# A change to a kernel

A Trainium2 kernel in raw Bass. Each change is traced through the code before it is run; then its result is given, and at the end why.

## The inputs

From the reference program:

~~~python
D_MODEL = 1024
BATCH = 1
SEQ = 128
DEPTH = 2
DEC_BATCH = 1
DEC_SEQ = 512
PAST_LEN = 256
GRID_W = 64
N_EVEN = (DEPTH + 1) // 2
N_ODD = DEPTH // 2
MIX_W = D_MODEL
HALF_W = MIX_W // 2
H_A = 4
DV_A = HALF_W // H_A
DK_A = DV_A // 2
GATE_RANK = 16
GLA_TAU = 16.0
GLA_CHUNK = 64
HD_B = 128
H_B = HALF_W // HD_B
KV_B = H_B // 2
HY_W = HALF_W
FILT_EMB = 33
FILT_BANDS = (FILT_EMB - 1) // 2
FILT_HID = 64
HY_MIN_DECAY = math.log(1e-2) / 1.5
HY_MAX_DECAY = math.log(1e-2) / 0.3
H_D = 4
V_D = HALF_W // H_D
NOPE_D = V_D
ROPE_D = NOPE_D // 2
Q_RANK = D_MODEL // 4
KV_RANK = D_MODEL // 8
FFN_H = -(-8 * D_MODEL // (3 * 256)) * 256
ROPE_THETA = 10000.0
Q_BLOCK = 128
EPS = 1e-6
EVEN_SIZES = [H_A * DK_A, H_A * DK_A, H_A * DV_A, H_A * DV_A, GATE_RANK, GATE_RANK, H_B * HD_B, KV_B * HD_B, KV_B * HD_B]
EVEN_SPLITS = [int(s) for s in np.cumsum(EVEN_SIZES)[:-1]]
IN_EVEN = sum(EVEN_SIZES)
ODD_SIZES = [3 * HY_W, Q_RANK, KV_RANK, ROPE_D]
IN_ODD = sum(ODD_SIZES)
~~~

The reference program's inputs, by name, type and shape:

~~~text
x_prompt: float32 [1, 128, 1024]
x_sample: float32 [1, 512, 1024]
state_gla_fwd: float32 [1, 1, 4, 64, 128]
state_gla_bwd: float32 [1, 1, 4, 64, 128]
cache_gqa_k: float32 [1, 1, 256, 2, 128]
cache_gqa_v: float32 [1, 1, 256, 2, 128]
cache_mla_ckv: float32 [1, 1, 256, 128]
cache_mla_kpe: float32 [1, 1, 256, 64]
c: float32 [1, 1024]
c_ctx: float32 [1024]
w_mod: float32 [2, 1024, 6144]
b_mod: float32 [2, 6144]
w_in_even: float32 [1, 1024, 2592]
w_gla_gate_f: float32 [1, 16, 256]
b_gla_gate_f: float32 [1, 256]
w_gla_gate_b: float32 [1, 16, 256]
b_gla_gate_b: float32 [1, 256]
g_gla_norm: float32 [1, 128]
g_gqa_q: float32 [1, 128]
g_gqa_k: float32 [1, 128]
w_out_even: float32 [1, 1024, 1024]
w_in_odd: float32 [1, 1024, 1984]
w_hy_conv: float32 [1, 3, 1536]
b_hy_conv: float32 [1, 1536]
hy_skip: float32 [1, 512]
w_filt1: float32 [1, 33, 64]
b_filt1: float32 [1, 64]
filt_freq: float32 [1, 64]
w_filt2: float32 [1, 64, 64]
b_filt2: float32 [1, 64]
w_filt3: float32 [1, 64, 1024]
g_mla_q: float32 [1, 256]
w_mla_qb: float32 [1, 256, 768]
g_mla_kv: float32 [1, 128]
w_mla_kvb: float32 [1, 128, 1024]
w_out_odd: float32 [1, 1024, 1024]
w_ffn_in: float32 [2, 1024, 5632]
w_ffn_out: float32 [2, 2816, 1024]
g_final: float32 [1024]
~~~

## The kernel

This version passes the check below. Parts that the changes do not touch are left out, as marked.

~~~python
from contextlib import ExitStack
import math
import numpy as np
import concourse.bass as bass
from concourse import mybir
F32 = mybir.dt.float32
F32R = mybir.dt.float32r
I8 = mybir.dt.int8
ACT = mybir.ActivationFunctionType
ALU = mybir.AluOpType
AX = mybir.AxisListType
P = 128
D = 1024
KD = D // P
# ... lines 15 to 112 left out
def build_program(nc, i_, o_):
    ctx = ExitStack()
    with ctx:
# ... lines 116 to 143 left out
        ssq = sb("ssq", [P, T])
        sq = sb("sq", [P, 2, T])
        tmp = sb("tmp", [P, 2, T])
        hbuf = sb("hbuf", [P, 4, T], at=sb_at["sq"])
# ... lines 148 to 210 left out
        cum = sb("cum", [P, 2, HP, T], at=sb_at["sq"])
# ... lines 212 to 232 left out
        nrs = [sb(f"nrs{a}", [P, T], at=sb_at[("zz", "ssq")[a]]) for a in range(2)]
# ... lines 234 to 262 left out
        x1c = sb("x1c", [P, 4, UW], at=sb_at["ssq"])
# ... lines 264 to 271 left out
        idftp = sb("idftp", [P, 2, LP], at=sb_at["ssq"])
# ... lines 273 to 302 left out
        first.gact = sb("gate_0", [P, T], at=sb_at["sq"])
        first.hidf = sb("hidden_0", [P, T], at=sb_at["sq"] + 4 * T)
# ... lines 305 to 349 left out
        s_const = sem("constants_loaded")
# ... lines 351 to 359 left out
        sq_ready = sem("square_ready")
        ssq_added = sem("square_added")
        ssq_sum = sem("squares_summed")
# ... lines 363 to 437 left out
        pool_step = sem("pool_step")
# ... lines 439 to 453 left out
        gv_ok = sem("gated_values")
# ... lines 455 to 461 left out
        y_mm = sem("inverse_multiplied")
# ... lines 463 to 497 left out
        U_OUT, U_FFN, Q_FFN = (U_OUT0, U_OUT1), (U_FFN0, U_FFN1), (1, 3)
# ... lines 499 to 593 left out
        def _(sp):
# ... lines 595 to 748 left out
            sp.dma_start(dft2[:, :, :], i_["c_dft"].rearrange("(t p) f -> p t f", p=P)).then_inc(mask_ld, 16)
            sp.wait_ge(unit_done, U_OUT1)
            sp.dma_start(wkvb[:, :], i_["w_mla_kvb"][0]).then_inc(f_w, 16)
            for k in range(2):
                heads = i_["w_mla_qb"][0, k * P:(k + 1) * P].rearrange("p (h c) -> p h c", h=H_D)
                sp.dma_start(wqb[:, k, 0:512].rearrange("p (h c) -> p h c", h=H_D), heads[:, :, 0:P]).then_inc(f_w, 16)
                sp.dma_start(wqb[:, k, 512:768].rearrange("p (h c) -> p h c", h=H_D), heads[:, :, P:P + ROPE]
                             ).then_inc(f_w, 16)
            sp.dma_start(rope2[:, :, :], i_["c_rope"][:, 2:4]).then_inc(f_w, 16)
            sp.dma_start(idft[:, :, :], i_["c_idft"].rearrange("(t p) f -> p t f", p=P)).then_inc(s_const, 16)
            sp.wait_ge(gv_ok, 4)
            sp.dma_start(idftp[:, :, :], i_["c_idft_p"].rearrange("(t p) f -> p t f", p=P)).then_inc(s_const, 16)
            sp.wait_ge(l_oc, 1)
            sp.dma_start(o_[6][0, 0], ckout[:, 0:P]).then_inc(out_st, 16)
            sp.dma_start(o_[7][0, 0], ckout[:, P:P + ROPE]).then_inc(out_st, 16)
            sp.wait_ge(y_mm, 4)
            first_out_loads(U_OUT1, i_["w_out_odd"][0])
            sp.wait_ge(at_lo, 2 * NJ)
            out_loads(U_OUT1, i_["w_out_odd"][0], range(2, 4))
            fast_in_load(NF)
            out_loads(U_OUT1, i_["w_out_odd"][0], range(4, KD))
            fast_loads(1)
            sp.wait_ge(p_dn, out_p[-1])
            sp.dma_start(gain[:, :], i_["g_final"].rearrange("(a d) -> a d", a=1).to_broadcast([P, D])).then_inc(s_vec, 16)
            for t in range(3):
                sp.wait_ge(fin_d[0], t + 1)
                sp.dma_start(o_[1][0, t * P:(t + 1) * P], yout[:, t, :]).then_inc(out_st, 16)
            for h in range(2):
                cols = slice(h * D // 2, (h + 1) * D // 2)
                sp.wait_ge(fin_d[0], 3 + h + 1)
                sp.dma_start(o_[1][0, 3 * P:4 * P, cols], yout[:, 3, cols]).then_inc(out_st, 16)
                sp.wait_ge(fin_d[1], h + 1)
                sp.dma_start(o_[0][0, :, cols], yout[:, 4, cols]).then_inc(out_st, 16)
            sp.wait_ge(out_st, 16 * (8 + 7))
        @block.gpsimd
        def _(pool):
            pool.memset(vrow[:, :], 0.0)
            pool.memset(brow[:, :], 0.0).then_inc(s_zero, 1)
            pool.memset(epst[:, :], EPS)
            pool.memset(ones[:, :], 1.0).then_inc(s_ones, 1)
            pool.memset(sc[:, :, :], 0.0).then_inc(s_ones, 1)
            pool.memset(wgate[:, :, :], 0.0).then_inc(s_zero, 1)
            pool.memset(scanm[:, :, :], 1.0).then_inc(s_ones, 1)
            pool.wait_ge(s_ones, 3)
            pool.memset(scanm[:, :, :].rearrange("p g (c t) -> p (g c) t", t=P)[:, :, 0:1], 0.0).then_inc(s_ones, 1)
            n_step = [0]
            def after(ins):
                n_step[0] += 1
                ins.then_inc(pool_step, 1)
                pool.wait_ge(pool_step, n_step[0])
            def level_diff(r):
                h = LEVELS[r]
                if r >= 3:
                    pool.wait_ge(sc_mm, 3 * (r - 2))
                blocks = HP * T // (2 * h)
                for side, dst in enumerate((lvl_q[r % 3], lvl_k[r % 3])):
                    if side and h == 1:
                        continue
                    if side and r == 1:
                        pool.wait_ge(n_ss, 6)
                    for e in range(2):
                        d = 1 - e if side == 0 else e
                        v = cum[:, d].rearrange("p g (b t) -> p (g b) t", t=2 * h)
                        edge = h - 1 if d == 0 else h
                        ins = pool.tensor_tensor(
                            dst.rearrange("p g (b t) -> p (g b) t", t=2 * h)[:, :, e * h:e * h + h],
                            v[:, :, e * h:e * h + h], v[:, :, edge:edge + 1].to_broadcast([P, blocks, h]), ALU.subtract)
                ins.then_inc(lvl_d, 1)
            pool.wait_ge(cum_ok, 1)
            pool.wait_ge(w_lo, N_EVEN_U)
            level_diff(0)
            level_diff(1)
            pool.wait_ge(unit_done, N_EVEN_U - 1)
            level_diff(2)
            level_diff(3)
            for r in range(4, len(LEVELS)):
                level_diff(r)
            pool.wait_ge(unit_done, N_EVEN_U)
            for d in range(2):
                v = cum[:, d].rearrange("p g (c t) -> p (g c) t", t=P)
# ... lines 829 to 834 stand in the diff
            pool.memset(kpz[:, :, :], 0.0).then_inc(s_zero, 1)
            pool.wait_ge(g_in, 48)
            for g, fold, flip in ((gcos, gfold[:, 0], False), (gsin, gfold[:, 1], True)):
                for i, (e, o) in enumerate(((0, 1), (2, 3))):
                    a, b = (g[:, o], g[:, e]) if flip else (g[:, e], g[:, o])
                    pool.tensor_tensor(fold if i == 0 else g[:, 1], a, b, ALU.subtract)
                    pool.tensor_tensor(g[:, e], g[:, e], g[:, o], ALU.add).then_inc(g_ok, 1)
                    if i == 0:
                        pool.wait_ge(g_ok, 3 if flip else 1)
            pool.wait_ge(u_ev, 2)
            pool.tensor_tensor(tp4[:, 0], specp[:, 0], gp[:, 0], ALU.mult)
            pool.tensor_tensor(tp4[:, 1], specp[:, 1], gp[:, 1], ALU.mult)
            pool.tensor_tensor(tp4[:, 2], specp[:, 0], gp[:, 1], ALU.mult)
# ... lines 848 to 853 stand in the diff
                if n:
                    pe.wait_ge(f_sin, 1)
                else:
                    pe.wait_ge(f_ld, 16 * 5)
                w, src = (wf1, zf) if n == 0 else (wf2, farg)
                pe.matmul(pm[0:64, 0:LS], w[:, :], src[:, 0:LS], start=True, stop=True)
                pe.matmul(pt[0:64, 0:LP], w[:, :], src[:, LS:T], start=True, stop=True).then_inc(f_mm, 1)
            def filter_project(t):
                if t >= 2:
                    pe.wait_ge(f_fr, t - 1)
                elif t == 0:
                    pe.wait_ge(f_w, 16 * 4)
                    pe.wait_ge(f_sin, 2)
                for a in range(2):
                    ins = pe.matmul(banks[FILTER_BANKS[t][a]], farg[:, t * P:(t + 1) * P], wf3[:, a * HY:(a + 1) * HY],
                                    start=True, stop=True)
                ins.then_inc(f_pr, 1)
            def filter_spectrum(n):
                if n >= 8:
                    pe.wait_ge(g_ev, n - 5)
                pe.wait_ge(f_ok, 2 if n < 4 else 4 if n < 8 else TT)
                b = banks[SPECTRUM_BANKS[n]]
                if n < 8:
                    kind, i, odd = n // 2 % 2, n % 2, n // 4
                    cols = slice(kind * 256 + i * P, kind * 256 + i * P + P)
                    for t in (2 * odd, 2 * odd + 1):
                        ins = pe.matmul(b, dft[:, t, cols], (hsum, hdif)[kind][:, t], start=t % 2 == 0, stop=t % 2 == 1)
                else:
                    ins = pe.matmul(b, dftp[:, (n - 8) * LP:(n - 7) * LP], (hsum, hdif)[n - 8][:, 4], start=True, stop=True)
                ins.then_inc(g_mm, 1)
            def mod_mm(n, w=None):
                s, loaded = mod_slot(n)
                u = n % MOD_GROUP
                pe.wait_ge(m_w[s], loaded)
                if u == 0:
                    pe.wait_ge(m_row, n // MOD_GROUP)
                for kk in range(2):
                    for j in range(4):
                        k = 2 * j + kk
                        ins = pe.matmul(pm[32 * j:32 * j + 32, 0:256], mod_window(n, k),
                                        (w or modw[s])[:, k * 256:(k + 1) * 256], start=u == 0 and kk == 0,
                                        stop=u == MOD_GROUP - 1 and kk == 1)
                ins.then_inc(m_mm, 1)
            def mod_tr(group):
                pe.wait_ge(m_row, group + 1)
                pe.wait_ge(m_red, group)
                for b in range(2):
                    ins = pe.transpose(pt[:, b * P:(b + 1) * P], modrow[:, b * P:(b + 1) * P], ident[:, :])
                ins.then_inc(m_t, 1)
            def norm_sum(q):
                pe.wait_ge(ssq_added, KD * (q + 1))
                a, b = (pm, pt) if q else (ub[:, 0], ub[:, 1])
                pe.matmul(a[:, 0:T1], ones[:, :], ssq[:, 0:T1], start=True, stop=True)
                pe.matmul(b[:, 0:T2], ones[:, :], ssq[:, T1:T], start=True, stop=True).then_inc(ssq_sum, 1)
            def first_mm(n):
                pe.wait_ge(m_first[n], 16)
                if n == 0:
                    pe.wait_ge(sc_ready, 1)
                for kk in range(2):
                    for j in range(4):
                        k = 2 * j + kk
                        ins = pe.matmul(ua[32 * j:32 * j + 32, 2, 0:256], mod_window(n, k),
                                        mod_first[n][:, k * 256:(k + 1) * 256], start=n == 0 and kk == 0,
                                        stop=n == MOD_FIRST - 1 and kk == 1)
                ins.then_inc(m_mm, 1)
            def first_tr():
                pe.wait_ge(m_row, 1)
                pe.wait_ge(vec_c, 1)
                for b in range(2):
                    ins = pe.transpose(ub[:, 2, b * P:(b + 1) * P], modrow[:, b * P:(b + 1) * P], ident[:, :])
                ins.then_inc(m_t, 1)
            filter_layer(0)
            pe.wait_ge(s_vec, 16 * 4)
            pe.transpose(ua[:, 2, 0:16], crow[:, :], ident[0:16, 0:16])
            pe.transpose(ub[:, 2, 0:P], brow[:, :], ident[:, :]).then_inc(vec_t, 1)
            for k in range(KD):
                if k >= 2:
                    pe.wait_ge(xt_c, k - 1)
                for t in range(TT):
                    if k == 0:
# ... lines 934 to 1288 left out
            def product(f, name, k0=0, k1=4):
# ... lines 1290 to 1300 left out
                for k in range(k0, k1):
                    if f % NF == 0:
                        if name in ("P2", "P6"):
                            pe.wait_ge(x_lo, KD * (f // NF) + 2 * k + (1 if name == "P2" else 2))
                        else:
                            pe.wait_ge(h_lo, KD * Q_FFN[f // NF] + k + (1 if name in ("P1", "P5") else 5))
# ... lines 1307 to 1314 left out
            def fast_in_unit(f):
# ... lines 1316 to 1340 left out
                if f % NF == 0:
                    norm_sum(Q_FFN[f // NF])
# ... lines 1343 to 1409 left out
            def latent_sum(m):
# ... lines 1411 to 1414 left out
                for dst, t0, t1 in ((pm, 0, T1), (pt, T1, T)):
                    for j in range(last + 1):
                        ins = pe.matmul(dst[:, 0:t1 - t0], ones[:, :], sq[:, j, t0:t1], start=j == 0, stop=j == last)
# ... lines 1418 to 1506 left out
            for c in range(4):
# ... lines 1508 to 1522 left out
                ins.then_inc(y_mm, 1)
# ... lines 1524 to 1530 left out
        def _(act):
            n_step = [0]
            def after(ins):
                n_step[0] += 1
                ins.then_inc(act_step, 1)
                act.wait_ge(act_step, n_step[0])
            def inv_sqrt(dst, parts):
                for cols, src in parts:
                    ins = act.activation(dst[:, cols], src, ACT.Ln, bias=epst[:, :])
                after(ins)
# ... lines 1541 to 1561 left out
            def square(q, n):
                if KD * q + n >= 2:
                    act.wait_ge(ssq_added, KD * q + n - 1)
                act.activation(sq[:, n % 2], x[:, n], ACT.Square, scale=D ** -0.5).then_inc(sq_ready, 1)
# ... lines 1566 to 1581 left out
            def norm_scale(q):
                act.wait_ge(ssq_sum, q + 1)
# ... lines 1584 to 1643 left out
            for n, (c0, w) in enumerate(EVEN_COLS):
# ... lines 1645 to 1656 left out
                if n == MOD_AT:
                    act.wait_ge(gate_x, 4)
                    flat = lambda t: t[:, :, :, :].rearrange("p a g t -> p (a g t)")
                    after(act.activation(flat(lgb), flat(lga), ACT.Abs))
                    after(act.activation(flat(lgb), flat(lgb), ACT.Exp, scale=-1.0))
# ... lines 1662 to 1809 left out
            def result_squares(m):
                act.wait_ge(xt_t, KD + m + 1)
                for e, t in enumerate(LAST_TILES[m // KD]):
                    ins = act.activation(sq[:, m % 2, e * P:(e + 1) * P], (pm, pt)[m % 2][:, e * P:(e + 1) * P], ACT.Square,
# ... lines 1814 to 1847 left out
            def x_tile(layer, n):
                b, k, q = fast[layer], n % 4, Q_FFN[layer]
# ... lines 1850 to 1881 left out
                act.wait_ge(ssq_added, KD * q + n - 1)
                act.activation(sq[:, n % 2], x[:, n], ACT.Square, scale=D ** -0.5).then_inc(sq_ready, 1)
# ... lines 1884 to 1920 left out
            def fast_in(e, f):
# ... lines 1922 to 1928 left out
                if f % NF == 0:
                    snapped(f, 1)
                    snapped(f, 2)
                    norm_scale(Q_FFN[f // NF])
# ... lines 1933 to 1961 left out
            def fast_out_next(e):
                hidden_last(e)
                for n in range(KD):
# ... lines 1965 to 1968 left out
                    act.wait_ge(ssq_added, 2 * KD + n - 1)
                    act.activation(sq[:, n % 2], x[:, n], ACT.Square, scale=D ** -0.5).then_inc(sq_ready, 1)
# ... lines 1971 to 1994 left out
            def latent_scale(m):
                act.wait_ge(u_shift, (CQ_U, CKV_U)[m] + 1)
                if m == 0:
                    for j in range(2):
                        act.activation(sq[:, j], cq[:, j], ACT.Square, scale=(2 * P) ** -0.5).then_inc(l_sq, 1)
                else:
                    act.activation(sq[:, 0], ckv[:, PAST:NKEY], ACT.Square, scale=P ** -0.5).then_inc(l_sq, 1)
# ... lines 2002 to 2090 left out
        def _(dve):
            n_step = [0]
            def after(ins):
                n_step[0] += 1
                ins.then_inc(dve_step, 1)
                dve.wait_ge(dve_step, n_step[0])
            def add_square(q, n):
                dve.wait_ge(sq_ready, KD * q + n + 1)
                if n == 0:
                    dve.tensor_copy(ssq[:, :], sq[:, 0]).then_inc(ssq_added, 1)
                else:
                    dve.wait_ge(ssq_added, KD * q + n)
                    dve.tensor_tensor(ssq[:, :], ssq[:, :], sq[:, n % 2], ALU.add).then_inc(ssq_added, 1)
            TWO_PI = (6.28125, 0.00193500518798828125, 2 * math.pi - 6.28125 - 0.00193500518798828125)
            ROUND = 12582912.0
            def filter_argument(n):
# ... lines 2107 to 2111 left out
                after(dve.tensor_scalar(farg[:, LS:T], pt[0:64, 0:LP], b, fr, ALU.add, ALU.mult))
                after(dve.tensor_scalar(fk[:, :], farg[:, :], 1.0 / (2 * math.pi), ROUND, ALU.mult, ALU.add))
                after(dve.tensor_scalar(fk[:, :], fk[:, :], ROUND, None, ALU.subtract))
                for part in TWO_PI:
                    after(dve.scalar_tensor_tensor(farg[:, :], fk[:, :], -part, farg[:, :], ALU.mult, ALU.add))
# ... lines 2117 to 2131 left out
            def filter_combine(t):
# ... lines 2133 to 2138 left out
                if t in (0, TT - 1):
                    after(dve.memset(ffb[0:1, 1, :], 0.0))
# ... lines 2141 to 2165 left out
            def mod_finish(layer, m0, m1):
# ... lines 2167 to 2171 left out
                after(ins)
                for at in (SCALE, SCALE + 24):
                    if 2 * m0 <= at < 2 * m1:
                        m_ = mod[:, layer, at:at + 8]
                        after(dve.tensor_scalar(m_, m_, 1.0, None, ALU.add))
# ... lines 2177 to 2203 left out
            def decays():
                dve.wait_ge(gate_l, 1)
                flat = lambda t: t[:, :, :, :].rearrange("p a g t -> p (a g t)")
                after(dve.scalar_tensor_tensor(flat(lga), flat(lga), 0.0, flat(lgb), ALU.min, ALU.subtract))
# ... lines 2208 to 2212 left out
                after(ins)
            def decays_back():
                tiles = lambda t: t.rearrange("p g (c t) -> p (g c) t", t=P)
                c1 = tiles(cum[:, 1])
                after(dve.tensor_tensor(tiles(lga[:, 1]), tiles(lga[:, 1]), c1, ALU.subtract))
                after(dve.tensor_tensor(tiles(lgb[:, 1]), tiles(lga[:, 1]),
                                        c1[:, :, P - 1:P].to_broadcast([P, HP * TT, P]), ALU.add))
                dve.tensor_copy(cum[:, 1], lgb[:, 1]).then_inc(cum_ok, 1)
            def head_rotate(k):
# ... lines 2222 to 2230 left out
                after(dve.tensor_tensor(t[:, :, 0:LS], t[:, :, 0:LS], rope[:, 0:1, :].to_broadcast([P, HP, LS]), ALU.mult))
                for a in range(2):
                    ins = dve.tensor_tensor(t[:, a, 0:LS], t[:, a, 0:LS], rot[a][:, :], ALU.add)
                after(ins)
# ... lines 2235 to 2342 left out
            def attention(layer, scale, dst, u_out):
                J = NJ * layer
                def maximum(n):
# ... lines 2346 to 2352 left out
                    after(dve.tensor_reduce(amax[:, c], src, AX.X, ALU.max))
# ... lines 2354 to 2401 left out
            def add_tile(q, n):
                dve.wait_ge(sq_ready, KD * q + n + 1)
                dve.wait_ge(ssq_added, KD * q + n)
                dve.tensor_tensor(ssq[:, :], ssq[:, :], sq[:, n % 2], ALU.add).then_inc(ssq_added, 1)
            def squares_begin(q):
                dve.wait_ge(ssq_sum, q)
                after(dve.memset(ssq[:, :], 0.0))
# ... lines 2409 to 2425 left out
                dve.wait_ge(g_hi, g + 1)
                w = 512 if group == 3 else 1024
                src = quarter(q, 0, 1024) if group == 0 else quarter(q + 1, 512, 1024) if group == 3 else fast[f // NF].wsum[:, :]
                dve.tensor_tensor(ring(wlo, g, w), src, ring(whi, g, w).bitcast(F32), ALU.subtract).then_inc(g_lo, 1)
            def out_rest(e, m):
                dve.wait_ge(g_hi, out_g[e] + m + 1)
                dve.tensor_tensor(out_place(e, m, 1), quarter(out_q[e] + m, 0, GROUP[e] * P),
                                  out_place(e, m, 0).bitcast(F32), ALU.subtract).then_inc(g_lo, 1)
            def weight_sum(f, n):
                q, wsum = in_q[f], fast[f // NF].wsum
                if n == 0:
                    if f % NF:
                        dve.wait_ge(g_lo, in_g[f - 1] + 3)
                    dve.wait_ge(q_ld[(q + 1) % 4], 16 * ((q + 1) // 4) + 32)
                    dve.tensor_tensor(wsum[:, 0:512], quarter(q + 1, 0, 512), quarter(q + 1, 512, 1024), ALU.add
                                      ).then_inc(g_sum, 1)
                elif n == 1:
                    dve.wait_ge(q_ld[q % 4], 16 * (q // 4) + 32)
                    dve.wait_ge(g_sum, 4 * f + 1)
                    dve.tensor_tensor(wsum[:, 512:1024], wsum[:, 0:512], quarter(q, 0, 512), ALU.subtract
                                      ).then_inc(g_sum, 1)
                elif n == 2:
                    dve.wait_ge(g_lo, in_g[f] + 2)
                    dve.tensor_tensor(wsum[:, 512:1024], quarter(q, 512, 1024), wsum[:, 512:1024], ALU.subtract
                                      ).then_inc(g_sum, 1)
                else:
                    dve.tensor_tensor(wsum[:, 0:512], quarter(q, 0, 512), quarter(q + 1, 0, 512), ALU.subtract
                                      ).then_inc(g_sum, 1)
            def x_shifts(layer):
                b = fast[layer]
                c = lambda at: mod[:, layer, 24 + at:24 + at + 4, :]
                dve.tensor_scalar(b.negscale[:, :, :], mod[:, layer, 24 + SCALE:24 + SCALE + KD, :], -1.0, None, ALU.mult)
                dve.tensor_copy(b.shifts[:, :, 0], c(SHIFT + 4))
                dve.tensor_tensor(b.shifts[:, :, 1], c(SHIFT + 4), c(SHIFT), ALU.subtract)
                dve.tensor_scalar(b.shifts[:, :, 2], c(SHIFT), 0.0, None, ALU.mult)
                after(dve.tensor_scalar(b.xa_lo[:, :, 1, 0:2], c(SHIFT), 0.0, None, ALU.mult))
            def x_tile(layer, n):
                b, k, q = fast[layer], n % 4, Q_FFN[layer]
                xmix, neg = b.xmix, b.negscale
                scale = lambda m, v=0: mod[:, layer, 24 + SCALE + m, v:v + 1]
                shift = mod[:, layer, 24 + SHIFT + n, :]
                x_ = x[:, n, 0:LH]
                e = 2 + LS - LH
                high = KD * (1 if layer == 0 else 5) + (2 * n if n < 4 else 4 * n - 8)
                parts = 12 * layer + (n if n < 4 else 2 * n - 4)
                dve.wait_ge(hmod, KD * (layer + 1) + n + 1)
                if n:
                    dve.wait_ge(h_lo, KD * q + n)
                hi, lo = (b.xa_hi[:, k, 0], b.xa_lo[:, k, 0]) if n < 4 else (b.xb_hi[k][:, :], b.xb_lo[k][:, :])
                if n < 4:
                    dve.scalar_tensor_tensor(xmix[:, 1, 2:HW], x_, neg[:, n, 0:1], xmix[:, 0, 2:HW], ALU.mult, ALU.add
                                             ).then_inc(xm_s, 1)
                else:
                    dve.tensor_copy(xmix[:, :, 0:2], b.shifts[:, k])
                    dve.scalar_tensor_tensor(xmix[:, 1, 2:e], x[:, n, LH:LS], scale(n), xmix[:, 1, 2:e],
                                             ALU.mult, ALU.add)
                    after(dve.scalar_tensor_tensor(xmix[:, 1, e:HW], x[:, n, LS:T], scale(n, 1), xmix[:, 1, e:HW],
                                                   ALU.mult, ALU.add))
                    dve.scalar_tensor_tensor(xmix[:, 0, 2:HW], x[:, k, 0:LH], scale(k), xmix[:, 1, 2:HW],
                                             ALU.mult, ALU.add).then_inc(xm_s, 1)
                dve.wait_ge(h_hi, high + 1)
                dve.tensor_tensor(lo[:, 0:2], shift, hi[:, 0:2].bitcast(F32), ALU.subtract)
                ins = dve.scalar_tensor_tensor(lo[:, 2:HW], x_, scale(n), hi[:, 2:HW].bitcast(F32), ALU.mult, ALU.subtract)
                if n < 4:
                    dve.wait_ge(h_hi, high + 2)
                    dve.tensor_tensor(b.xa_lo[:, k, 1, 2:HW], xmix[:, 1, 2:HW], b.xa_hi[:, k, 1, 2:HW].bitcast(F32),
                                      ALU.subtract).then_inc(h_lo, 1)
                else:
                    ins.then_inc(x_lo, 1)
                    hi, lo = b.xq_hi[k], b.xq_lo[k]
                    dve.wait_ge(xm_s, parts + 1)
                    dve.scalar_tensor_tensor(xmix[:, 2, 2:HW], x_, neg[:, n, 0:1], xmix[:, 0, 2:HW],
                                             ALU.mult, ALU.add).then_inc(xm_s, 1)
                    dve.wait_ge(h_hi, high + 2)
                    dve.tensor_tensor(lo[:, 1], xmix[:, 0], hi[:, 1].bitcast(F32), ALU.subtract).then_inc(x_lo, 1)
                    dve.wait_ge(h_hi, high + 3)
                    dve.tensor_tensor(lo[:, 0, 0:2], shift, hi[:, 0, 0:2].bitcast(F32), ALU.subtract)
                    dve.scalar_tensor_tensor(lo[:, 0, 2:e], x[:, n, LH:LS], scale(n), hi[:, 0, 2:e].bitcast(F32),
                                             ALU.mult, ALU.subtract)
                    dve.scalar_tensor_tensor(lo[:, 0, e:HW], x[:, n, LS:T], scale(n, 1), hi[:, 0, e:HW].bitcast(F32),
# ... lines 2506 to 2512 stand in the diff
                    ins = dve.scalar_tensor_tensor(x[:, n, a:b], src, mod[:, layer, 24 * half + GATE + n, v:v + 1],
                                                   x[:, n, a:b], ALU.mult, ALU.add)
# ... lines 2515 to 2521 stand in the diff
                for n in range(KD):
                    u = U_OUT[layer] + n
                    dve.wait_ge(unit_done, u + 1)
                    residual(layer, sets[u % 2], n, 0).then_inc(unit_free[u % 2], 1)
                    dve.wait_ge(unit_free[u % 2], u // 2 + 1)
                    dve.sem_inc(x_up, 1)
                    x_tile(layer, n)
                    if n < 6:
                        w_rest(u + 2, u % 2, 1024)
                    if n == 0:
                        weight_sum(f, 0)
                        weight_sum(f, 1)
                    elif n == 1:
                        in_rest(f, 0)
                    elif n == 2:
                        in_rest(f, 1)
                    elif n == 3:
                        weight_sum(f, 2)
                        weight_sum(f, 3)
                    elif n == 6:
                        in_rest(f, 2)
            def combined(f, n):
                bank, name, half = ((1, "P2", 0), (2, "P3", 1), (0, "P7", 1), (0, "P4", 0))[n]
                dve.wait_ge(p_dn, after_product(f, name))
                dve.wait_ge(sn_ok, 4 * f + (1, 3, 2, 4)[n])
                if n == 0 and f % NF:
                    dve.wait_ge(hid_f, f)
                elif n == 0:
                    dve.wait_ge(h_lo, KD * Q_FFN[f // NF] + KD)
                if n == 2:
                    dve.wait_ge(g_pre, f + 1)
                b = fast[f // NF]
                dve.tensor_tensor(b.sums[:, half, :], fast_set(in_u[f])[:, bank, 0:HW], b.snap[(0, 0, 1, 1)[n]][:, :],
                                  ALU.add).then_inc(f_add, 1)
            def scaled(f, n, dst):
                dve.wait_ge(f_add, 4 * f + 2 * n + 2)
                return dve.tensor_tensor(halves(dst[:, :]), fast[f // NF].sums[:, :, 2:HW], halves(rstd[:, 0, :]), ALU.mult)
            def gate_first(f):
                combined(f, 0)
            def gate_second(f):
                combined(f, 1)
                if f % NF == 0:
                    dve.wait_ge(rs_ready, Q_FFN[f // NF] + 1)
                scaled(f, 0, fast[f // NF].gact)
                dve.tensor_copy(shifted[:, f % 2, 0], fast[f // NF].sums[:, 0, 0:2]).then_inc(g_pre, 1)
            def up_second(f):
                combined(f, 3)
                scaled(f, 1, fast[f // NF].hidf).then_inc(f_rs, 1)
            def hidden_product(f):
                dve.wait_ge(f_rs, f + 1)
                dve.wait_ge(g_act, f + 1)
                h, c = fast[f // NF].hidf, fast[f // NF]
                for v, (a, b) in enumerate(((0, LS), (LS, T))):
                    ins = dve.scalar_tensor_tensor(h[:, a:b], h[:, a:b], c.sums[:, 0, v:v + 1], c.gact[:, a:b],
                                                   ALU.add, ALU.mult)
                ins.then_inc(hid_f, 1)
            def hidden_rest(e, f):
                dve.wait_ge(hid_hi, f + 1)
                h, b = f - FIRST_F[e], fast[f // NF]
                dve.tensor_tensor(b.hid_lo[:, h], b.hidf[:, :], b.hid_hi[:, h].bitcast(F32), ALU.subtract
                                  ).then_inc(hid_lo, 1)
            def fast_in(e, f):
                first, last = f == FIRST_F[e], f == FIRST_F[e] + GROUP[e] - 1
                if not first:
                    up_second(f - 1)
                if f % NF:
                    in_rest(f, 2)
                if not first:
                    hidden_product(f - 1)
                if not last:
                    weight_sum(f + 1, 0)
                gate_first(f)
                in_rest(f, 3)
                if not last:
                    weight_sum(f + 1, 1)
                if not first:
                    hidden_rest(e, f - 1)
                if last:
                    out_rest(e, 0)
                else:
# ... lines 2602 to 2643 left out
            def fast_out_next(e):
                squares_begin(2)
                for m in range(KD):
# ... lines 2647 to 2654 left out
                    add_tile(2, m)
# ... lines 2656 to 2667 left out
            def outer_taps(first, count):
                g = first // 4
                for n in range(first, first + count):
# ... lines 2671 to 2674 left out
                    after(dve.scalar_tensor_tensor(dst, uh[:, m, 0:CW], w(0), dst, ALU.mult, ALU.add))
# ... lines 2676 to 2731 left out
            t4 = [sq[:, 0, 0:HY], sq[:, 1, 0:HY], tmp[:, 0, 0:HY], tmp[:, 1, 0:HY]]
            def unfold(i):
# ... lines 2734 to 2738 left out
                after(dve.tensor_tensor(spec[:, 4 * i + 2], even_s, odd_s, ALU.add))
# ... lines 2740 to 2742 left out
            def product(i, upper):
# ... lines 2744 to 2748 left out
                after(dve.tensor_tensor(t4[3], b, gc[m], ALU.mult))
                dve.tensor_tensor(a, t4[0], t4[1], ALU.subtract)
                after(dve.tensor_tensor(b, t4[2], t4[3], ALU.add))
            def fold(i):
                r, r_, m, m_ = (spec[:, 4 * i + n] for n in range(4))
                dve.tensor_tensor(spec[:, EVEN_OUT[i][0]], r, r_, ALU.add)
                after(dve.tensor_tensor(r, r, r_, ALU.subtract))
# ... lines 2756 to 2770 left out
            after(dve.tensor_tensor(rot2[:, 1, :], kp[:, 0:LS], rope2[:, 0, :], ALU.mult))
# ... lines 2772 to 2777 left out
            for g in range(2):
# ... lines 2779 to 2781 left out
                after(dve.tensor_tensor(q, q, rope2[:, 0, :], ALU.mult))
# ... lines 2783 to 2788 left out
            for c in range(4):
                dve.wait_ge(y_mm, c + 1)
# ... lines 2791 to 2797 left out
                after(dve.scalar_tensor_tensor(t_[:, LS:T], gv[:, c, LS + 1:T + 1], sk, banks[YP_BANKS[c]][:, 0:LP],
# ... lines 2799 to 2863 left out
~~~

## The check

Each version is built for the chip and then run in the instruction-level simulator with its race detector on. The run must end, and the outputs must be finite and agree with the reference within bounds. A version can fail by a data race, a semaphore race, a deadlock, NaN or inf, wrong values, a read of memory that it has not written, or a refusal by the build. The simulator fills memory that was never written with NaN and refuses most reads of bytes that still belong to an earlier tile. The race detector takes semaphore waits and drains, with what follows from them, as order. Queue order serves between TensorE's matmuls and transposes, except in the row-tile case below; on another engine it does not order a compute instruction's write after an earlier compute instruction's read, whatever the distance. It also counts as data races, when nothing orders them, two engines on one PSUM bank and 32-partition quadrant, reads included; two matmuls from different row tiles of one tiling mode into one bank and quadrant; and two Pool instructions in which different Q7 cores both read or both write the same 16 partitions, the cores being counted from each operand's start partition. A wait on an engine's compute instruction covers its earlier compute instructions. Most reads of SBUF or PSUM bytes last written under another tensor's name are refused, padding included.

## Change 1, to the kernel above

~~~diff
--- before.py
+++ after.py
@@ -829,6 +829,15 @@
                 e = P - 1 if d == 0 else 0
                 pool.tensor_tensor(skeys[:, d].rearrange("p g (c t) -> p (g c) t", t=P), v,
                                    v[:, :, e:e + 1].to_broadcast([P, HP * TT, P]), ALU.subtract).then_inc(st_d, 1)
+            def add_tiles(q):
+                pool.wait_ge(ssq_sum, q)
+                after(pool.memset(ssq[:, :], 0.0))
+                for n in range(KD):
+                    pool.wait_ge(sq_ready, KD * q + n + 1)
+                    if n:
+                        pool.wait_ge(ssq_added, KD * q + n)
+                    pool.tensor_tensor(ssq[:, :], ssq[:, :], sq[:, n % 2], ALU.add).then_inc(ssq_added, 1)
+            add_tiles(Q_FFN[0])
             pool.wait_ge(unit_done, U_ODD + 1)
             for c in (0, LS + 1, UW - 2):
                 pool.memset(uh[:, :, c:c + 1], 0.0)
@@ -848,6 +857,7 @@
             after(pool.tensor_tensor(tp4[:, 3], specp[:, 1], gp[:, 0], ALU.mult))
             pool.tensor_tensor(specp[:, 0], tp4[:, 0], tp4[:, 1], ALU.subtract)
             pool.tensor_tensor(specp[:, 1], tp4[:, 2], tp4[:, 3], ALU.add).then_inc(yp_ok, 1)
+            add_tiles(Q_FFN[1])
         @block.tensor
         def _(pe):
             def filter_layer(n):
@@ -2506,7 +2516,6 @@
                                              ALU.mult, ALU.subtract)
                     dve.wait_ge(h_hi, high + 4)
                     dve.tensor_tensor(lo[:, 2:4], xmix[:, 1:3], hi[:, 2:4].bitcast(F32), ALU.subtract).then_inc(h_lo, 1)
-                add_tile(q, n)
             def residual(layer, bank_set, n, half):
                 for a, b, v, src in ((0, T1, 0, bank_set[:, 0, 0:T1]), (T1, LS, 0, bank_set[:, 2, 0:LS - T1]),
                                      (LS, T, 1, bank_set[:, 2, LS - T1:T2])):
@@ -2515,7 +2524,6 @@
                 return ins
             def fast_out_proj(layer):
                 f = NF * layer
-                squares_begin(Q_FFN[layer])
                 if layer:
                     dve.wait_ge(x_up, KD * (NG + 1) * layer)
                 x_shifts(layer)
~~~

### Trace

1. The hunks, in order.
   - Hunk 1 adds Pool's `add_tiles(q)` and calls it with `Q_FFN[0]` = 1, after the `skeys` subtractions. It touches `ssq`, `sq`, `ssq_sum`, `sq_ready`, `ssq_added` and `pool_step`.
   - Hunk 2 calls `add_tiles(Q_FFN[1])`, q = 3, after the increment of `yp_ok`.
   - Hunk 3 drops `add_tile(q, n)` from DVE's `x_tile`.
   - Hunk 4 drops `squares_begin(Q_FFN[layer])` from DVE's `fast_out_proj`.

2. Operand legality. `ssq` is `[P, T]` and `sq[:, n % 2]` is `[P, T]`, both F32 in SBUF. The Trainium skill's GPSIMD page lists `memset` and elementwise work in SBUF, and no PSUM operand appears. Each operand starts at partition 0, so each core handles the same 16 partitions throughout. This closes.

3. Do the counts work for q = 1? Pool waits `ssq_sum` >= 1, clears `ssq`, and `after` waits for the memset on `pool_step`. For n = 0 it waits `sq_ready` >= 9 and raises `ssq_added` from 8 to 9. For n = 3 it waits 12 and `ssq_added` >= 11. For n = 7 it waits 16 and 15, and leaves 16. `norm_sum(1)` waits `KD * (q + 1)` = 16. For q = 3 the waits run from `sq_ready` 25 to 32, and the last addition leaves `ssq_added` at 32. The counts agree.

4. Do two incrementing engines mix on `ssq_added`? DVE's `squares_begin(2)` waits `ssq_sum` >= 2, which follows PE's wait for 16. Pool's q = 3 turn waits `ssq_sum` >= 3, which follows 24. The turns are ordered, so no semaphore race appears.

5. Does Pool now block work that others need? After the first call its next printed wait is `unit_done, U_ODD + 1`, which belongs to the odd layer, after FFN 0. After the second call the Pool block ends. ACT's `ssq_added` wait of `KD * q + n - 1` is met as the additions proceed. No cycle shows.

6. Is the reuse of `sq` by `gate_0` and `hidden_0` safe after the additions? DVE's `scaled` for the first gate follows `rs_ready`, `Q_FFN + 1`. The printed side has `norm_scale` waiting `ssq_sum`, whose matmul waited for all eight additions. Pool's last read of `sq` completes before that, though the line raising `rs_ready` is left out.

7. When may the early memset run? `ssq_sum` >= 1 is met by the first norm of layer 0. The other preceding Pool waits are `unit_done, N_EVEN_U` and its own `skeys` work. The removed `squares_begin(1)` stood in `fast_out_proj(0)`, behind all of DVE's mixer work. Meanwhile `nrs[1]` is placed `at=sb_at["ssq"]` with shape `[P, T]`, exactly these bytes. Its uses are left out, so the first call is under suspicion without a printed line to prove it. Nothing on Pool waits for the mixer's results before the memset.

8. When may the second memset run? `ssq_sum` >= 3 follows the norm that opens layer 1, long before its output projection. Program order puts the memset after `specp[:, 1]` and its `yp_ok` increment, and the only `after` there is for `tp4[:, 3]`. Who owns the bytes at this point? `idftp` is `[P, 2, LP]` at `sb_at["ssq"]`. SP loads it after `gv_ok` >= 4:
   `sp.dma_start(idftp[:, :, :], i_["c_idft_p"]...).then_inc(s_const, 16)`.
   Pool waits on neither `gv_ok`, `s_const` nor `y_mm`.

9. Could an earlier Pool wait order that DMA before the memset, indirectly? The printed ones are `g_in`, `g_ok` and `u_ev` >= 2, which concern the forward transform. Even if one covered the load, `idftp` exists for the inverse transform on the spectrum products that Pool has just finished, raising `yp_ok`. The inverse group ends in `ins.then_inc(y_mm, 1)` for c = 0 to 3, and no Pool wait on `y_mm` precedes the memset. Pool's write of 640 floats per partition covers all 256 floats of `idftp` (LP = 128) while PE's reads are still to come. The matmul lines are left out, but a table that SP loads there must be consumed by that stage.

10. Did the deleted line close this? Yes: DVE waits `y_mm, c + 1` for c = 0 to 3 before reaching `fast_out_proj(1)`, so its memset followed all four inverse groups. Pool inherits none of those waits. `x1c`, also at `ssq`, lost the same protection, though Pool's wait for `u_ev` >= 2 may still order its uses through other engines.

11. Ranking. The memset against the `idftp` load and reads is unordered on any schedule. The `nrs[1]` overlap would come earlier in time and is the same kind of fault. A read refused for a foreign name, or wrong values, could follow from the overwritten table, but the conflicting unordered accesses come first. The forecast is a data race on the bytes of `ssq`.

Verdict before the run: it fails with a data race (chance of passing: 4 in 100).

### Result

The version failed with a data race.

~~~text
RaceCondition: Single-core race (core 0)
WRITE(ssq_64) without proper synchronization with prior op WRITE(idftp_168) that updates constants_loaded to 112, but this WRITE only waited on constants_loaded >= 80. The prior op is SDMA packets on HWDGE queue of SP (qSPDynamicHW) engines 0,1,2,3,4,5,6,7,8,9,10,11,12,13,14,15 (#204 on engine 0).
Prior Instruction I-606 :  SP DMACopy wait:S[gated_values]>=4 out=[dt.float32@idftp_168_set:[[256, 128], [128, 2], [1, 128]]] in=[dt.float32@in_c_idft_p_set:[[128, 128], [16384, 2], [1, 128]]] queue=qSPDynamicHW mode=Copy oob_is_err=True cce_op=AluOpType.bypass single_packet=False ant_dge_precooked=True  update:S[constants_loaded]+=16
Current Instruction I-892 :  PL Memset wait:S[squares_summed]>=3 out=[dt.float32@ssq_64_set:[[640, 128], [1, 640]]] mode=Const constant=0  update:S[pool_step]++1
~~~

## Trying a fix

Step 8 found it: I-892, Pool's `ssq` memset, counts only 80 of I-606's 112 on `constants_loaded`. Its `ssq_sum` >= 3 precedes `idftp`'s turn. The first write must follow `sq_ready`; a copy there serves both calls, curing step 7's early memset too.

~~~diff
--- before.py
+++ after.py
@@ -832,10 +832,11 @@
             def add_tiles(q):
                 pool.wait_ge(ssq_sum, q)
-                after(pool.memset(ssq[:, :], 0.0))
                 for n in range(KD):
                     pool.wait_ge(sq_ready, KD * q + n + 1)
-                    if n:
+                    if n == 0:
+                        pool.tensor_copy(ssq[:, :], sq[:, 0]).then_inc(ssq_added, 1)
+                    else:
                         pool.wait_ge(ssq_added, KD * q + n)
-                    pool.tensor_tensor(ssq[:, :], ssq[:, :], sq[:, n % 2], ALU.add).then_inc(ssq_added, 1)
+                        pool.tensor_tensor(ssq[:, :], ssq[:, :], sq[:, n % 2], ALU.add).then_inc(ssq_added, 1)
             add_tiles(Q_FFN[0])
             pool.wait_ge(unit_done, U_ODD + 1)
~~~

The copy waits for `sq_ready` >= 25. ACT's square reads `x[:, 0]`, which DVE's `residual` writes after its four `y_mm` waits, so the load and PE's reads likely come earlier. Counts stay: the copy raises `ssq_added` to 25, the last addition to 32. Sums are unchanged. The remaining risk is an ordering through DVE's dropped additions that left-out ACT lines of layer 1 relied on; layer 0 raised no such report. Chance of passing: 85 in 100.

The patched version passed the check.

The run bears out the cure (the patched version was not run on a chip). The additions stay on Pool; the early clear is given up. "The first write must follow `sq_ready`" is too strong: at the second call a wait on `y_mm` >= 4 before the memset could serve too. "curing step 7's early memset too" names a fault that no run showed. The order from `residual` to ACT's square rests on left-out waits, which the forecast marks likely. That DVE reaches `fast_out_proj(1)`, and with it `residual`, after its `y_mm` waits rests on a call that is also left out.

## Why change 1 failed

A clear of shared bytes must be ordered after every earlier tenant's last use; a count of norm sums says nothing of a later loan. The message names only the write of `idftp` by its load; that the inverse reads the table afterwards rests on left-out lines.

Before the change, `squares_begin(3)` sat on DVE behind its `y_mm` waits. A chip could be harmed too: the Trainium skill's overview says engines synchronize only through semaphores, so the memset could zero the table before the inverse reads it.

The trace in hindsight. Steps 8 to 10 decided it.

Step 11 is false in "The `nrs[1]` overlap would come earlier in time and is the same kind of fault": the failing run had the first call behind it in Pool's program order when it stopped at the second memset, and it reported nothing there. Step 7 had left that as an unproved suspicion. Step 7's list of the preceding Pool waits is also incomplete: `level_diff` waits on `sc_mm` and on `n_ss` >= 6, and Pool waits on `cum_ok` and `w_lo` as well, so "Nothing on Pool waits for the mixer's results before the memset" does not follow from the printed code.

Step 10's "`x1c`, also at `ssq`, lost the same protection" rested on left-out lines; the message does not name `x1c`.

Step 9's list of the printed waits is incomplete: `unit_done, U_ODD + 1` and `ssq_sum` >= 3 also stand before the second memset. The message shows that none of Pool's waits there ordered the load.

To carry over. When a write to a shared buffer moves to another engine, list every tensor whose bytes overlap the buffer and check that the write in its new place is ordered, directly or through other engines, after the last earlier use of each; the old engine's earlier waits do not move with it.
